# A change to a kernel

A Trainium2 kernel in raw Bass. Each change is traced through the code before it is run; then its result is given, and at the end why.

## The inputs

From the reference program:

~~~python
D_MODEL = 1024
BATCH = 1
SEQ = 128
DEPTH = 1
DEC_BATCH = 1
DEC_SEQ = 256
PAST_LEN = 128
GRID_W = 64
EPS = 1e-6
GLA_HEADS = 4
GLA_DK = 64
GLA_DV = 128
GLA_GATE_RANK = 16
GLA_GATE_NORM = 16.0
GLA_CHUNK = 32
GLA_KEY_W = GLA_HEADS * GLA_DK
GLA_VAL_W = GLA_HEADS * GLA_DV
MLA_HEADS = 4
Q_LORA = 256
KV_LORA = 128
NOPE_DIM = 64
ROPE_DIM = 32
V_DIM = 128
QK_DIM = NOPE_DIM + ROPE_DIM
MLA_OUT_W = MLA_HEADS * V_DIM
ROPE_THETA = 10000.0
ATTN_BLOCK = 128
MIX_W = GLA_VAL_W + MLA_OUT_W
IN_WIDTHS = (GLA_KEY_W, GLA_KEY_W, GLA_VAL_W, GLA_VAL_W, GLA_GATE_RANK, GLA_GATE_RANK, Q_LORA, KV_LORA, ROPE_DIM)
D_IN = sum(IN_WIDTHS)
N_EXPERTS = 64
TOP_K = 8
N_GROUPS = 8
TOPK_GROUPS = 4
D_EXPERT = 256
ROUTED_SCALE = 2.5
MOE_BLOCK = 128
kernel_name = 'hybrid_gla_mla_moe_diffusion_step'
~~~

The reference program's inputs, by name, type and shape:

~~~text
x_prompt: float32 [1, 128, 1024]
x_sample: float32 [1, 256, 1024]
c: float32 [1, 1024]
state_gla_fwd: float32 [1, 1, 4, 64, 128]
state_gla_bwd: float32 [1, 1, 4, 64, 128]
cache_mla_ckv: float32 [1, 1, 128, 128]
cache_mla_krope: float32 [1, 1, 128, 32]
c_ctx: float32 [1024]
w_ada: float32 [1, 1024, 6144]
b_ada: float32 [1, 6144]
g_norm1: float32 [1, 1024]
g_norm2: float32 [1, 1024]
w_in: float32 [1, 1024, 1984]
w_gk_fwd: float32 [1, 16, 256]
b_gk_fwd: float32 [1, 256]
w_gk_bwd: float32 [1, 16, 256]
b_gk_bwd: float32 [1, 256]
g_gla_out: float32 [1, 128]
g_q_lora: float32 [1, 256]
w_uq: float32 [1, 256, 384]
g_kv_lora: float32 [1, 128]
w_ukv: float32 [1, 128, 768]
g_qk_q: float32 [1, 96]
g_qk_k: float32 [1, 96]
w_out: float32 [1, 1024, 1024]
w_router: float32 [1, 1024, 64]
b_router: float32 [1, 64]
w_exp_gate: float32 [1, 64, 1024, 256]
w_exp_up: float32 [1, 64, 1024, 256]
w_exp_down: float32 [1, 64, 256, 1024]
w_sh_gate: float32 [1, 1024, 256]
w_sh_up: float32 [1, 1024, 256]
w_sh_down: float32 [1, 256, 1024]
~~~

## The kernel

This version passes the check below. Parts that the changes do not touch are left out, as marked.

~~~python
from contextlib import ExitStack
import numpy as np
import concourse.bass as bass
from concourse import mybir
F32 = mybir.dt.float32
F32R = mybir.dt.float32r
BF16 = mybir.dt.bfloat16
I32 = mybir.dt.int32
ALU = mybir.AluOpType
ACT = mybir.ActivationFunctionType
AX = mybir.AxisListType
P = 128
# ... lines 13 to 15 left out
TOK = NT * P
EPS = 1e-6
GH, GDK, GDV = 4, 64, 128
MH, NOPE, ROPE, VD = 4, 64, 32, 128
QK = NOPE + ROPE
# ... lines 21 to 38 left out
def shape_constants():
    i = np.arange(P)
    ident = np.eye(P, dtype=np.float32)
    before = (i[:, None] <= i[None, :]).astype(np.float32)
    after = (i[:, None] >= i[None, :]).astype(np.float32)
# ... lines 44 to 46 left out
    pos = np.arange(2 * P)
    ang = np.stack([(pos // GRID_W)[:, None] * freq, (pos % GRID_W)[:, None] * freq], 1)
# ... lines 49 to 64 left out
    step = np.broadcast_to(SLOT * np.arange(TOK // SLOT), (P, TOK // SLOT))
    four = np.broadcast_to(4 * np.arange(NOVER // 4), (P, NOVER // 4))
    token = np.broadcast_to((TOK - np.arange(TOK)).astype(np.float32), (P, TOK))
    mine = (i[:, None] // QTR == (np.arange(2 * QPU) % QPU)[None, :]).astype(np.float32)
    number = TOK - i[:, None] - P * np.arange(NT)[None, :]
# ... lines 70 to 74 left out
for _n, _w in (("ident", P), ("before", P), ("after", P), ("strict", P), ("cos", 2 * ROPE), ("sin", 2 * ROPE),
               ("slot", PAIR), ("earlier", NG * NG), ("ones", P), ("token", TOK), ("mine", 2 * QPU), ("number", NT),
               ("over", NOVER), ("percol", 1), ("minus", NE), ("rankof", QMAIN), ("qoff", QMAIN + QOVER),
               ("step", TOK // SLOT), ("four", NOVER // 4)):
# ... lines 79 to 86 left out
for _n, _w in (("g_gla_out", GDV), ("g_q_lora", QL), ("g_kv_lora", KL), ("g_qk_q", QK), ("g_qk_k", QK), ("b_router", NE)):
# ... lines 88 to 94 left out
def build(nc, A, O):
    ctx = ExitStack()
    with ctx:
# ... lines 98 to 105 left out
        prob = at("prob", 10, [P, MH, TOK])
        cqT = at("cqT", 16, [P, 2, TOK])
        ckvnT = at("ckvnT", 19, [P, 4 * P])
        hT = at("hT", 22, [P, NC, TOK])
        probT = at("probT", 22, [P, MH, NT, P])
        prob0 = at("prob0", 28, [P, MH, P])
        prob0T = at("prob0T", 30, [P, MH, P])
# ... lines 113 to 116 left out
        key = at("key", 58.875, [P, 4, MH, QK])
        qry = at("qry", 64.875, [P, NT, MH, QK])
        keyT = at("keyT", 69.375, [QK, MH, 4 * P])
        qryT = at("qryT", 77.375, [QK, MH, TOK])
# ... lines 121 to 130 left out
        decay_p = at("decay_p", 94, [P, 4, TOK])
        decay_m = at("decay_m", 100, [P, 4, TOK])
        kend = at("kend", 106, [P, 4, 2, P])
        kendT = at("kendT", 110, [P, 4, 2, P])
        attn = at("attn", 114, [P, 2, 2, 2, P])
        state0 = at("state0", 118, [P, 2, 2, GDV])
        state1 = at("state1", 120, [P, 4, 2, GDV])
        ada1 = at("ada1", 156, [P, NC, 2, 512])
        ada2 = [at("ada2a", 156, [P, 2 * D]), at("ada2b", 179, [P, 2 * D])]
        w_uq = at("w_uq", 164, [P, 2, MH * QK])
# ... lines 141 to 145 left out
        qkT = at("qkT", 199, [P, 4, TOK])
# ... lines 147 to 149 left out
        sq2 = at("sq2", 34, [P, 4 * MH * QK])
# ... lines 151 to 185 left out
        lrT = at("lrT", 7.5, [32, TOK])
# ... lines 187 to 191 left out
        nmax, psum_p, rden = sm(NT, MH), sm(NT, MH), sm(NT, MH)
        gsm = sm(3, 12)
        gex = sm(3, 12)
        gtot = sm(2, NT)
        gqs = at("gqs", 9.0, [P, QK])
# ... lines 197 to 203 stand in the diff
        S = {n: sem(n) for n in names}
        ada1_in = [sem(f"ada1_in{k}") for k in range(NC)]
        ada2_in = [sem(f"ada2_in{k}") for k in range(2)]
        gt1 = at("gt1", 164, [P, 2, D])
        add2 = at("add2", 172, [P, 2, D])
# ... lines 209 to 214 left out
        h2T = at("h2T", 62, [P, NC, TOK])
# ... lines 216 to 235 left out
        place = at("place", 193, [P, 2, TOK], F32R)
# ... lines 237 to 247 left out
        h2_dram = nc.dram_tensor("h2_spill", [TOK, D], F32, kind="Internal").ap()
# ... lines 249 to 270 left out
        cmpc = rtile(TOK // SLOT)
# ... lines 272 to 294 left out
        misc = (["lrT"] + [f"z{k}" for k in range(4)] + ["ckvT", "cqT0", "cqT1"]
                + [f"kv{t}{n}" for t in range(4) for n in range(2)] + [f"qm{t}" for t in range(NT)]
                + [f"keyT{h}" for h in range(MH)] + [f"qryT{h}" for h in range(MH)]
                + ["A00", "A01", "kendT0", "kendT1", "U0", "U1", "p0T", "o0"] + [f"p1T{h}" for h in range(MH)]
                + ["A10", "A11", "pv0", "pv1", "o1", "mT00", "mT01"] + [f"p2T{h}" for h in range(MH)]
# ... lines 300 to 305 stand in the diff
        wo = [f"wo{t}{n}" for t in range(NT) for n in range(2)] + [f"sg{t}" for t in range(NT)]
        wo_no = {n: k for k, n in enumerate(wo)}
        hr = [f"{n}{t}{x}" for t in range(NT) for n, x in (("h", 0), ("h", 1), ("r", ""))] \
            + [f"sa{t}" for t in range(NT)] + [f"sd{t}{n}" for t in range(NT) for n in range(2)]
        hr_no = {n: k for k, n in enumerate(hr)}
        NADA = 16
        def mbank(n, w=512):
            return ps[:, 5 + misc_no[n] % 3, 0:w]
# ... lines 314 to 323 left out
        def _(sp):
            def load(dst, src, s, n=16):
                sp.dma_start(dst, src).then_inc(S[s], n)
            load(keep[:], A["c_keep"], "consts_in")
            load(x_sb[:, 0, :], A["x_prompt"][0], "x_in")
            load(x_sb[:, 1:3, :], A["x_sample"][0].rearrange("(t p) d -> p t d", p=P), "x_in")
            load(cols[:, 0:44], A["c_cols"], "cols_in")
            w_ada = rows_pc(A["w_ada"][0], 6 * D)
            w_in = A["w_in"][0].rearrange("(c p) n -> p c n", p=P)
            low, high = slice(0, NC // 2), slice(NC // 2, NC)
            for h in range(2):
                for c in range(NC):
                    if h:
                        sp.wait_ge(S["ada1_used"], c + 1)
# ... lines 338 to 344 left out
            load(tconst[:], A["c_trunk"], "consts_in")
            load(rows[:], A["c_rows"].partition_broadcast(P), "consts_in")
            load(wgk[:], A["c_wgk"], "consts_in")
            load(krope[:, 3, :], A["cache_mla_krope"][0, 0], "cache_in")
            load(ckvn[:, 3, :], A["cache_mla_ckv"][0, 0], "cache_in")
            load(w_v[:], w_in[:, :, 512:1024], "w_v_in")
            load(w_g[:], w_in[:, :, 1024:1536], "w_g_in")
            sp.wait_ge(S["ada1_used"], 2 * NC)
            load(w_uq[:], A["w_uq"][0].rearrange("(p c) n -> p c n", c=2), "w_u_in")
            load(w_ukv[:], A["w_ukv"][0], "w_u_in")
            bias = A["b_ada"][0:1, 2 * D:].rearrange("a (j n m) -> a j n m", n=4, m=512)
# ... lines 356 to 358 left out
            for n in range(2):
                load(g2m[32 * n:32 * n + 2], A["g_norm2"][0:1, n * 512:(n + 1) * 512].partition_broadcast(2), "brow_in")
            for k in range(NADA):
# ... lines 362 to 365 left out
                if k == 7:
                    sp.wait_ge(S["proj_done"], proj_no["qk3"] + 1)
                    load(state0[:, 0], A["state_gla_fwd"][0, 0].rearrange("(b h) k v -> (h k) b v", h=2), "state_in")
                    load(state0[:, 1], A["state_gla_bwd"][0, 0].rearrange("(b h) k v -> (h k) b v", h=2), "state_in")
                    sp.wait_ge(S["ckv_ready"], 1)
# ... lines 371 to 373 left out
            load(w_out[:], rows_pc(A["w_out"][0], D), "w_out_in")
# ... lines 375 to 379 left out
            sp.wait_ge(S["out_done"], 32)
            load(x1[:, 0, :], A["x_prompt"][0], "x10_in")
            sp.wait_ge(S["mod_out"], 16 * 8)
            for s in range(2):
                load(gt1[:, s], mod_dram[0, s:s + 1].partition_broadcast(P), "gt1_in")
# ... lines 385 to 391 stand in the diff
            sp.dma_start(x1[:, 1:3, :], A["x_sample"][0].rearrange("(t p) d -> p t d", p=P)).then_inc(S["x1_in"], 16)
            sp.wait_ge(S["misc_done"], misc_no["o2"] + 1)
            sp.wait_ge(S["out_done"], 64)
            sp.dma_start(w_router[:], rows_pc(A["w_router"][0], NE)).then_inc(S["w_router_in"], 16)
            for s in range(2):
# ... lines 397 to 405 left out
            def gate_of(e):
                return A["w_exp_gate"][0, e].rearrange("(p c) n -> p c n", c=NC)
            def up_of(e):
                return A["w_exp_up"][0, e].rearrange("(p c) n -> p c n", c=NC)
            def down_of(e):
                return A["w_exp_down"][0, e].rearrange("(p c) n -> p c n", c=2)
# ... lines 412 to 414 left out
            sp.dma_start(w_shgu[:, 0], rows_pc(A["w_sh_gate"][0], DE)).then_inc(S["shgu_in"], 16)
            sp.dma_start(w_shgu[:, 1], rows_pc(A["w_sh_up"][0], DE)).then_inc(S["shgu_in"], 16)
            sp.dma_start(late[:], A["c_late"]).then_inc(S["late_in"], 16)
# ... lines 418 to 421 left out
            sp.dma_start(w_shd[:], A["w_sh_down"][0].rearrange("(p c) n -> p c n", c=2)).then_inc(S["shd_in"], 16)
# ... lines 423 to 449 left out
        @block.tensor
        def _(pe):
            def mm(out, l, r, first, last):
                return nc.tensor.matmul(out, l, r, start=first, stop=last)
# ... lines 454 to 460 stand in the diff
                if k >= 4:
                    pe.wait_ge(S["proj_sb"], k - 3)
                return pbank(n)
            ada_next = [0]
# ... lines 465 to 479 left out
            def ada1_piece(h, c):
# ... lines 481 to 485 left out
                last.then_inc(S["ada1_used"], 1)
# ... lines 487 to 502 left out
            def qk_rows(k, cs=range(NC)):
                if cs[0] == 0 and k:
                    pe.wait_ge(S["lr_sb"], NT)
                o = (open_proj(f"qk{k}") if cs[0] == 0 else pbank(f"qk{k}"))[:, 0:TOK]
# ... lines 507 to 549 left out
            for k in range(4):
                qk_rows(k, second if k == 0 else range(NC))
                if k == 0:
                    pe.wait_ge(S["lr_sb"], NT)
                    o = open_misc("lrT")
                    for t in range(NT):
                        last = nc.tensor.transpose(o[0:32, t * P:(t + 1) * P], lrM[:, t, :], ident)
                    last.then_inc(S["misc_done"], 1)
# ... lines 558 to 564 stand in the diff
                        mm(o[:, 0:TOK], wgk[:, g // 2, g % 2, :], lrT[:], True, True).then_inc(S["misc_done"], 1)
                    pe.wait_ge(S["ckv_ready"], 1)
                    pe.wait_ge(S["cache_in"], 32)
                    o = open_misc("ckvT")
                    for t in range(4):
                        last = nc.tensor.transpose(o[:, t * P:(t + 1) * P], ckvn[:, t, :], ident)
                    last.then_inc(S["misc_done"], 1)
                    pe.wait_ge(S["cqn_ready"], 1)
                    for c in range(2):
                        o = open_misc(f"cqT{c}")
                        for t in range(NT):
                            last = nc.tensor.transpose(o[:, t * P:(t + 1) * P], mla[:, t, c:QL:2], ident)
                        last.then_inc(S["misc_done"], 1)
                    ada()
            pe.wait_ge(S["w_v_in"], 16)
# ... lines 580 to 592 stand in the diff
                    last = mm(o[:, 0:MH * QK], cqT[:, c, t * P:(t + 1) * P], w_uq[:, c, :], c == 0, c == 1)
                last.then_inc(S["misc_done"], 1)
            ada()
            for t in (1, 2):
                token_rows(f"v{t}", t, w_v)
# ... lines 598 to 603 left out
            for h in range(MH):
                o = open_misc(f"keyT{h}")
                for t in range(4):
                    last = nc.tensor.transpose(o[0:QK, t * P:(t + 1) * P], key[:, t, h, :], ident)
                last.then_inc(S["misc_done"], 1)
            pe.wait_ge(S["qry_ready"], 1)
            for h in range(MH):
                o = open_misc(f"qryT{h}")
                for t in range(NT):
                    last = nc.tensor.transpose(o[0:QK, t * P:(t + 1) * P], qry[:, t, h, :], ident)
# ... lines 614 to 620 stand in the diff
            last.then_inc(S["proj_done"], 1)
            def scores(t):
                for h in range(MH):
                    o = open_proj(f"s{t}{h}")
                    mm(o[:, 0:TOK], qryT[:, h, t * P:(t + 1) * P], keyT[:, h, P:], True, True).then_inc(S["proj_done"], 1)
            def gla_scores(t):
                o = [open_misc(f"A{t}{par}") for par in range(2)]
# ... lines 628 to 630 left out
                        for par in range(2):
                            r = slice(par * GDK, (par + 1) * GDK)
                            last[par] = mm(o[par][:, (hh * 2 + d) * P:(hh * 2 + d + 1) * P],
                                           decay_m[r, d * 2 + hh, t * P:(t + 1) * P],
                                           decay_p[r, d * 2 + hh, t * P:(t + 1) * P], True, True)
# ... lines 636 to 642 stand in the diff
                for h in range(GH):
                    oh = o[:, h * GDV:(h + 1) * GDV]
                    for d in range(2):
                        last = mm(oh, attn[:, h % 2, h // 2, d, :], v_sb[:, t, h * GDV:(h + 1) * GDV], d == 0, not t and d == 1)
                    if t:
                        for d in range(2):
                            last = mm(oh, decay_p[:, d * 2 + h // 2, t * P:(t + 1) * P], stateP[:, t - 1, d, h, :], False, d == 1)
                last.then_inc(S["misc_done"], 1)
            def prob_t(t):
                for h in range(MH):
                    o = open_misc(f"p{t}T{h}")
                    pe.wait_ge(S["prob_ready"], 4 + (t - 1) * MH + h + 1)
                    for k in range(NT):
# ... lines 656 to 662 stand in the diff
                        last = mm(o[:, h * VD:(h + 1) * VD], probT[:, h, k, :], val[:, 1 + k, h, :], k == 0, k == NT - 1)
                last.then_inc(S["misc_done"], 1)
            scores(1)
            pe.wait_ge(S["qe_ready"], 1)
            gla_scores(0)
            pe.wait_ge(S["kend_ready"], 1)
            for n in range(2):
                o = open_misc(f"kendT{n}")
# ... lines 671 to 677 stand in the diff
                for m in range(2):
                    k = 2 * n + m
                    for h in range(GH):
                        r = h % 2 * GDK
                        last = mm(o[r:r + GDK, (m * 2 + h // 2) * GDV:(m * 2 + h // 2 + 1) * GDV],
                                  kendT[:, k, h // 2, r:r + GDK], v_sb[:, combos[k][1], h * GDV:(h + 1) * GDV], True, True)
                last.then_inc(S["misc_done"], 1)
            pe.wait_ge(S["prob_ready"], 4)
            o = open_misc("p0T")
            for h in range(MH):
                last = nc.tensor.transpose(o[:, h * P:(h + 1) * P], prob0[:, h, :], ident)
            last.then_inc(S["misc_done"], 1)
# ... lines 690 to 696 stand in the diff
            last.then_inc(S["misc_done"], 1)
            def mixed_t(t):
                pe.wait_ge(S["mix_done"], t + 1)
                for n in range(2):
                    o = open_misc(f"mT{t}{n}")
                    for c in range(4):
                        last = nc.tensor.transpose(o[:, c * P:(c + 1) * P], mixed[:, t, 4 * n + c::NC], ident)
                    last.then_inc(S["misc_done"], 1)
# ... lines 705 to 711 stand in the diff
                        pe.wait_ge(S["proj_sb"], proj_no["s21"] + 1)
                    else:
                        pe.wait_ge(S["wo_sb"], k - 2)
                o = wbank(f"wo{t}{n}")
                for c in cs:
# ... lines 717 to 800 left out
            o = open_misc("pos")
# ... lines 802 to 804 left out
            last.then_inc(S["misc_done"], 1)
            o = open_misc("key")
# ... lines 807 to 809 left out
            for t in range(NT):
                mm(o[0:NE, NE:NE + 2], maskb[:, t, :], countb, t == 0, False)
            mm(o[0:NE, NE:NE + 2], lc("minus")[0:1], ident[0:1, 0:2], False, True).then_inc(S["misc_done"], 1)
            shared_up(1, range(6, NC))
            pe.wait_ge(S["ownm_ready"], 1)
# ... lines 815 to 821 stand in the diff
                    pe.wait_ge(S["weight_ready"], NT)
                for t in range(NT):
                    last = nc.tensor.transpose(o[0:NE, t * P:(t + 1) * P], z[:, t, :], ident)
# ... lines 825 to 831 stand in the diff
                    last = mm(o[:, t * QMAIN:(t + 1) * QMAIN], z[0:NE, t, :], ownm[0:NE], True, True)
                last.then_inc(S["misc_done"], 1)
            pe.wait_ge(S["cnt_sb"], 1)
            o = open_misc("start")
            mm(o[0:NE, 0:1], strict[0:NE, 0:NE], ntile[0:NE], True, True).then_inc(S["misc_done"], 1)
# ... lines 837 to 844 left out
            o = open_misc("overR")
            mm(o[0:1, 0:NOVER], lc("percol")[0:NE], owner[0:NE], True, True)
            mm(o[0:1, NOVER:NOVER + 1], ntile[0:NE], ones[0:NE, 0:1], True, True).then_inc(S["misc_done"], 1)
# ... lines 848 to 853 left out
            last.then_inc(S["misc_done"], 1)
            o = open_misc("overK")
# ... lines 856 to 858 left out
            last.then_inc(S["misc_done"], 1)
# ... lines 860 to 911 left out
                    last.then_inc(S["scat_done"], 1)
            def scaled(k, unit, opens):
                n, t = last_order[k]
                return mm(ps[:, last_bank[k], :], place[:, unit, t * P:(t + 1) * P].bitcast(F32),
                          yscaled[:, min(t, 1), n * 512:(n + 1) * 512], opens, not opens)
# ... lines 917 to 923 stand in the diff
                pe.wait_ge(xg_in[half], 16)
                for n in range(2):
                    tokens_t(half, n)
            pe.wait_ge(S["hr_sb"], len(hr))
            n_pairs = pe.value_load(jobs[0:1, NJOB:NJOB + 1], min_val=NMAIN // 2, max_val=NUNIT // 2)
# ... lines 929 to 976 left out
        def _(act):
# ... lines 978 to 983 left out
            def root(v, t, r):
                roots[0] += 1
                act.wait_ge(S["rn_in"], roots[0])
                own(nc.scalar.activation(t, v, ACT.Ln))
                nc.scalar.activation(r, t, ACT.Exp, scale=-0.5).then_inc(S["rn_out"], 1)
            def take(n, out, w=512, rowsn=P, scale=None):
                act.wait_ge(S["proj_done"], proj_no[n] + 1)
                i = pbank(n, w)[0:rowsn]
                if scale is None:
                    nc.scalar.copy(out, i).then_inc(S["proj_sb"], 1)
                else:
                    nc.scalar.mul(out, i, scale).then_inc(S["proj_sb"], 1)
# ... lines 996 to 1002 left out
            act.sem_inc(S["rn_ln"], 1)
            root(v1, t1, r1)
            for c in range(NC):
                act.wait_ge(S["xT_done"], c + 1)
                nc.scalar.copy(hT[:, c, :], ps[:, 4 + c % 4, 0:TOK]).then_inc(S["xT_sb"], 1)
            for t in range(NT):
                act.wait_ge(S["proj_done"], proj_no[f"mla{t}"] + 1)
                nc.scalar.copy(lrM[:, t, :], pbank(f"mla{t}")[:, 0:32]).then_inc(S["lr_sb"], 1)
                nc.scalar.copy(mla[:, t, :], pbank(f"mla{t}")[:, 32:448]).then_inc(S["proj_sb"], 1)
            act.wait_ge(S["proj_sb"], NT)
            for t in range(NT):
                own(nc.scalar.activation(sq[:, 0:QL], mla[:, t, 0:QL], ACT.Square, accum_out=ss2[:, 0, t:t + 1]))
                own(nc.scalar.activation(sq[:, 0:KL], mla[:, t, QL:QL + KL], ACT.Square, accum_out=ss2[:, 1, t:t + 1]))
            act.sem_inc(S["rn_ln"], 1)
# ... lines 1017 to 1023 stand in the diff
            for k in range(2, 4):
                take(f"qk{k}", qkT[:, k, :], TOK)
            act.wait_ge(S["gate_d"], 1)
            nc.scalar.activation(gex, gsm, ACT.Exp, scale=1.0 / GATE_NORM).then_inc(S["decay_ready"], 1)
# ... lines 1028 to 1030 left out
            take("v0", v_sb[:, 0, :])
            root(vk, tk, rk)
            take("v1", v_sb[:, 1, :])
            root(vq, tq, rq)
            take("v2", v_sb[:, 2, :])
# ... lines 1036 to 1038 left out
            nc.scalar.preload_act_table_set("natural_log_exp_and_others")
            act.wait_ge(S["max_ready"], 1)
            for h in range(MH):
                i = nc.scalar.activation(prob0[:, h, :], pbank("s0")[:, h * P:(h + 1) * P], ACT.Exp,
                                         bias=nmax[:, 0, h:h + 1], accum_out=psum_p[:, 0, h:h + 1])
# ... lines 1044 to 1059 stand in the diff
                if t == 2:
                    act.wait_ge(S["x1_half"], 1)
                    nc.scalar.activation(sq3[:, 0:512], x1[:, t, 0:512], ACT.Square, accum_out=ssa).then_inc(S["sq_half"], 1)
                h = slice(512 if t == 2 else 0, D)
                act.wait_ge(S["x1_ready"], t + 1)
# ... lines 1065 to 1067 left out
            def h2_take(t):
                for n in range(1 if t == 2 else 2):
                    act.wait_ge(S["hr_done"], hr_no[f"h{t}{n}"] + 1)
                    nc.scalar.copy(h2T[:, 4 * n:4 * n + 4, t * P:(t + 1) * P],
# ... lines 1072 to 1082 left out
            def shared_turned(t):
                act.wait_ge(S["hr_done"], hr_no[f"sa{t}"] + 1)
                nc.scalar.copy(sh_aT[t][:].rearrange("p f j -> p (f j)"), hbank(f"sa{t}", 2 * P)).then_inc(S["hr_sb"], 1)
            def shared_out(t):
                act.wait_ge(S["h2_out"], 16 * NT)
                for n in range(2):
                    act.wait_ge(S["hr_done"], hr_no[f"sd{t}{n}"] + 1)
                    nc.scalar.copy(acc[:, t, n * 512:(n + 1) * 512], hbank(f"sd{t}{n}")).then_inc(S["hr_sb"], 1)
# ... lines 1091 to 1116 left out
            def take_turned(p, half):
# ... lines 1118 to 1120 left out
                nc.scalar.copy(ast[:].rearrange("p f s -> p (f s)"), ps[:, 3, 0:2 * P]).then_inc(S["ast_ready"], 1)
            def high_y(p, half):
                u = 2 * p + half
                act.wait_ge(S["scat_done"], 6 * u + 6)
                for n in range(2):
                    act.wait_ge(S["y_done"], 2 * u + n + 3)
                    nc.scalar.copy(ys[:, 0, n * 512:(n + 1) * 512], ps[:, 1 + n, :]).then_inc(S["yh_done"], 1)
            def tokens(p, half):
                act.wait_ge(S["xt_done"], 4 * p + 2 * half + 1)
                nc.scalar.copy(xs[:, 0:4, half * P:(half + 1) * P], ps[:, 4 + 2 * half, :].rearrange("p (c s) -> p c s", c=4))\
# ... lines 1131 to 1152 left out
        def _(dve):
# ... lines 1154 to 1160 left out
            def root(v, t, r, last=None):
                roots[0] += 1
                dve.wait_ge(S["rn_out"], roots[0])
# ... lines 1164 to 1167 left out
            def take(n):
                dve.wait_ge(S["misc_done"], misc_no[n] + 1)
                return mbank(n)
            def freed(i):
                i.then_inc(S["misc_sb"], 1)
# ... lines 1173 to 1184 left out
            V.memset(ps[:, 4, TOK:], 0.0)
# ... lines 1186 to 1190 left out
            dve.wait_ge(S["rn_ln"], 1)
            V.tensor_scalar(v1, ss1, 1.0 / D, EPS, ALU.mult, ALU.add).then_inc(S["rn_in"], 1)
# ... lines 1193 to 1196 left out
            for h in range(2):
                dve.wait_ge(S["ada1_used"], NC * (h + 1))
# ... lines 1199 to 1209 left out
                for c in range(a, b):
                    dve.wait_ge(S["xT_sb"], c + 1)
                    for s, x, y in ((0, 0, P), (1, P, TOK)):
# ... lines 1213 to 1215 left out
            dve.wait_ge(S["rn_ln"], 2)
            own(V.tensor_scalar(v2[:, 0, :], ss2[:, 0, :], 1.0 / QL, EPS, ALU.mult, ALU.add))
            V.tensor_scalar(v2[:, 1, :], ss2[:, 1, :], 1.0 / KL, EPS, ALU.mult, ALU.add).then_inc(S["rn_in"], 1)
            dve.wait_ge(S["rn_in"], 2)
            i = take("lrT")
            freed(V.tensor_copy(lrT[:], i[0:32, 0:TOK]))
# ... lines 1222 to 1226 left out
            last.then_inc(S["ckv_ready"], 1)
# ... lines 1228 to 1230 left out
            last.then_inc(S["cqn_ready"], 1)
            dve.wait_ge(S["proj_done"], proj_no["mla2"] + 1)
            for k in range(4):
                i = take(f"z{k}")
                freed(V.tensor_scalar(decay_m[:, k, :], i[:, 0:TOK], gkcol[:, k:k + 1], None, ALU.add))
            i = take("ckvT")
            freed(V.tensor_copy(ckvnT[:], i))
            for c in range(2):
                i = take(f"cqT{c}")
                freed(V.tensor_copy(cqT[:, c, :], i[:, 0:TOK]))
            own(V.tensor_scalar(gqs[:], row("g_qk_q"), QK ** -0.5, None, ALU.mult))
            dve.wait_ge(S["gate_l"], 1)
# ... lines 1243 to 1251 left out
            V.tensor_copy(gsm[:, 2, :].unsqueeze(2), seg_p[:, :, P - 1:P]).then_inc(S["gate_e"], 1)
            dve.wait_ge(S["gate_e"], 1)
# ... lines 1254 to 1259 left out
            V.tensor_tensor(seg_m, seg_p, seg_p[:, :, mid:mid + 1].to_broadcast([P, 12, P]), ALU.subtract)\
                .then_inc(S["gate_d"], 1)
            for t in range(4):
                for n in range(2):
                    i = take(f"kv{t}{n}")[:, 0:384].rearrange("p (h w) -> p h w", w=NOPE + VD)
                    V.tensor_copy(key[:, t, 2 * n:2 * n + 2, 0:NOPE], i[:, :, 0:NOPE])
                    freed(V.tensor_copy(val[:, t, 2 * n:2 * n + 2, :], i[:, :, NOPE:]))
            for t in range(NT):
                i = take(f"qm{t}")
                freed(V.tensor_copy(qry[:, t].rearrange("p h w -> p (h w)"), i[:, 0:MH * QK]))
# ... lines 1270 to 1276 left out
            def qk_norm(z, n, ss, v, t, r, gain, first):
                w = z[:].rearrange("p t h w -> p (t h) w")
                q = sq2[:, 0:n * MH * QK].rearrange("p (a w) -> p a w", w=QK)
                own(V.tensor_tensor(q, w, w, ALU.mult))
                own(V.tensor_reduce(ss.rearrange("p t h -> p (t h)"), q, AX.X, ALU.add))
                V.tensor_scalar(v, ss, 1.0 / QK, EPS, ALU.mult, ALU.add).then_inc(S["rn_in"], 1)
                root(v, t, r)
                own(V.tensor_tensor(w, w, r.rearrange("p t h -> p (t h)").unsqueeze(2).to_broadcast([P, n * MH, QK]), ALU.mult))
                own(V.tensor_tensor(w, w, gain.unsqueeze(1).to_broadcast([P, n * MH, QK]), ALU.mult))
# ... lines 1286 to 1296 left out
                                               s[:, :, half, :].unsqueeze(1).to_broadcast([P, MH, 2, ROPE // 4]), ALU.mult)
                    own(last)
                    own(V.tensor_tensor(rot, a, b, ALU.add))
            dve.wait_ge(S["krope_ready"], 1)
            qk_norm(key, 4, ssk, vk, tk, rk, row("g_qk_k"), True)
# ... lines 1302 to 1307 stand in the diff
                    last = V.tensor_scalar(kend[:, k, b, :], decay_m[:, d * 2 + b, t * P:(t + 1) * P],
                                           gex[:, 1, d * 6 + b * 3 + t:d * 6 + b * 3 + t + 1], None, ALU.mult)
            last.then_inc(S["kend_ready"], 1)
            def g(kind, d, b, t):
                k = d * 6 + b * 3 + t
                return gex[:, kind, k:k + 1]
            dve.wait_ge(S["state_in"], 32)
            dve.wait_ge(S["zero_ready"], 1)
            for d in range(2):
                near = 1 if d == 0 else 2
                for b in range(2):
                    for hh in range(2):
# ... lines 1320 to 1331 stand in the diff
                .then_inc(S["max_ready"], 1)
            def maxima(t, heads=range(MH)):
                for h in heads:
                    dve.wait_ge(S["proj_done"], proj_no[f"s{t}{h}"] + 1)
                    V.tensor_reduce(nmax[:, t, h:h + 1], pbank(f"s{t}{h}", TOK), AX.X, ALU.max, negate=True)\
                        .then_inc(S["max_ready"], 1)
            def gla_masks(t):
                if t:
                    dve.wait_ge(S["misc_done"], misc_no[f"o{t - 1}"] + 1)
                m = tc("before")[:, 0:1]
                for par in range(2):
                    i = take(f"A{t}{par}").rearrange("p (a d j) -> p a d j", a=2, d=2)
                    masks = tconst[:, TCW["before"][0]:TCW["before"][0] + 2 * P].rearrange("p (d j) -> p d j", d=2)
                    freed(V.tensor_tensor(attn[:, par], i, masks.unsqueeze(1).to_broadcast([P, 2, 2, P]), ALU.mult))
            def gla_take(t):
                i = take(f"o{t}")
                freed(V.tensor_copy(mixed[:, t, 0:512], i))
            def prob_take(t):
                if t == 2:
                    dve.wait_ge(S["misc_done"], misc_no["pv1"] + 1)
                for h in range(MH):
                    i = take(f"p{t}T{h}")
                    freed(V.tensor_copy(probT[:, h].rearrange("p k q -> p (k q)"), i[:, 0:TOK]))
            def pv_take(t):
                dve.wait_ge(S["prob_ready"], MH + t * MH)
                own(V.reciprocal(rden[:, t, :], psum_p[:, t, :]))
                i = take(f"pv{t}").rearrange("p (h w) -> p h w", h=MH)
# ... lines 1359 to 1372 stand in the diff
            def mixed_take(t):
                for n in range(2):
                    i = take(f"mT{t}{n}").rearrange("p (c j) -> p c j", c=4)
# ... lines 1376 to 1392 stand in the diff
                    own(V.scalar_tensor_tensor(state1[:, 2 + d, b, :], state0[:, d, b, :], g(2, d, b, near), state1[:, 2 + d, b, :],
                                               ALU.mult, ALU.add))
                    for hh in range(2):
                        r = slice(hh * GDK, (hh + 1) * GDK)
                        last = V.tensor_scalar(stateP[r, far - 1, d, 2 * b + hh, :], state1[r, 2 + d, b, :], g(0, d, b, far)[r], None, ALU.mult)
# ... lines 1398 to 1434 left out
            def norm2(t):
# ... lines 1436 to 1441 left out
                V.tensor_scalar(v3[:, t:t + 1], ss3[:, t:t + 1], 1.0 / D, va if t == 2 else EPS, ALU.mult, ALU.add).then_inc(S["rn_in"], 1)
# ... lines 1443 to 1525 left out
                V.tensor_tensor(sh_a[t][:], wbank(f"sg{t}")[:, DE:], sh_sil[:], ALU.mult).then_inc(S["wo_sb"], 1)
                dve.wait_ge(S["wo_sb"], wo_no[f"sg{t}"] + 1)
                dve.sem_inc(S["sh_a_ready"], 1)
            i = take("pos")
            freed(V.scalar_tensor_tensor(posp, i[:, 0:NT * NE].rearrange("p (t e) -> p t e", t=NT), 1.0, picked, ALU.add, ALU.mult))
# ... lines 1531 to 1543 stand in the diff
            freed(V.tensor_copy(poT[0:NE].rearrange("p t j -> p (t j)"), i[0:NE, 0:TOK]))
            i = take("tabG")
            freed(V.tensor_copy(gaT[0:NE].rearrange("p t j -> p (t j)"), i[0:NE, 0:TOK]))
            V.tensor_scalar(wide[0:NE], rank[0:NE], float(WIDE), float(QTR), ALU.is_lt, ALU.mult)
            own(V.tensor_scalar(narrow[0:NE], rank[0:NE], float(NE - WIDE), float(QTR), ALU.is_ge, ALU.mult))
# ... lines 1549 to 1554 left out
            i = take("tabJ")
            off = lc("qoff").unsqueeze(1)
            freed(V.scalar_tensor_tensor(posq[:, :, 0:QMAIN], i[:, 0:NT * QMAIN].rearrange("p (t j) -> p t j", t=NT), -1.0,
                                         off[:, :, 0:QMAIN].to_broadcast([P, NT, QMAIN]), ALU.add, ALU.subtract))
            def gates(i, a, b):
                i = i[:, 0:NT * (b - a) * QPU].rearrange("p (t u j) -> p t u j", t=NT, j=QPU)
                own(V.tensor_copy(gmov[:, :, a:b, 0:QPU], i))
                freed(V.tensor_tensor(gmov[:, :, a:b, QPU:2 * QPU], i, gmov[:].bitcast(F32)[:, :, a:b, 0:QPU], ALU.subtract))
            V.memset(gmov[:, :, 0:NUNIT, 2 * QPU + 1:].bitcast(F32), 0.0)
            V.tensor_copy(gmov[:, :, 0:NUNIT, 2 * QPU:2 * QPU + 1], number.unsqueeze(2).unsqueeze(3).to_broadcast([P, NT, NUNIT, 1]))
            gates(take("tabK"), 0, NMAIN)
# ... lines 1566 to 1570 left out
            def gate_slots(p):
                dve.wait_ge(S["gates_done"], p + 1)
                o = ps[:, 2 if isinstance(p, int) else 3, PAIR:PAIR + 2 * GCOL].rearrange("p (k g) -> p k g", k=2)
                V.tensor_scalar(slot_row[:].unsqueeze(2), o[:, :, 2 * QPU:2 * QPU + 1], -1.0, float(TOK), ALU.mult, ALU.add).then_inc(S["row_ready"], 1)
                V.tensor_copy(next_slots[:, 0:2].unsqueeze(2), o[:, :, 2 * QPU:2 * QPU + 1])
# ... lines 1576 to 1588 stand in the diff
            own(V.tensor_scalar(owner2[0:NE], ov, end[0:NE], None, ALU.is_lt))
            own(V.tensor_tensor(owner[0:NE], owner[0:NE], owner2[0:NE], ALU.mult))
            own(V.tensor_scalar(offs[0:NE], ov, base[0:NE], -float(SLOT), ALU.subtract, ALU.mult))
            V.scalar_tensor_tensor(offs[0:NE], offs[0:NE], cap[0:NE], owner[0:NE], ALU.subtract, ALU.mult).then_inc(S["owner_ready"], 1)
# ... lines 1593 to 1599 stand in the diff
            i = take("overJ")
            V.memset(posq[:, :, QMAIN + QOVER:], -1.0)
            freed(V.scalar_tensor_tensor(posq[:, :, QMAIN:QMAIN + QOVER], i[:, 0:NT * QOVER].rearrange("p (t j) -> p t j", t=NT), -1.0,
# ... lines 1603 to 1611 stand in the diff
                dve.wait_ge(S["next_ready"], p + 1)
                V.tensor_copy(slots, next_slots).then_inc(S["slots_done"], 1)
                dve.wait_ge(S["slots_done"], p + 1)
            def places(k):
                V.tensor_scalar(place[:, k, :], token, gtok[:, k:k + 1], None, ALU.is_equal).then_inc(S["place_ready"], 1)
# ... lines 1617 to 1698 left out
        def _(pool):
            G = nc.gpsimd
            pool.wait_ge(S["ada1_used"], 2 * NC)
# ... lines 1702 to 1708 left out
            for t in range(4):
                i = G.tensor_copy(key[:, t, :, NOPE:], krope[:, t, :].unsqueeze(1).to_broadcast([P, MH, ROPE]))
# ... lines 1711 to 1720 left out
            def gather(p):
                pool.wait_ge(S["row_ready"], p + 1)
                pool.sem_inc(S["row_taken"], 1)
                for half in range(2):
                    G.indirect_dma_start(xg[:, half], None, h2_dram, bass.IndirectOffsetOnAxis(ap=slot_row[:, half:half + 1], axis=0),
                                         bounds_check=TOK - 1, oob_is_err=False)\
# ... lines 1727 to 1742 left out
def kernel(**inputs):
# ... lines 1744 to 1766 left out
    A = {n: nc.dram_tensor(f"in_{n}", v.shape, _mybir.dt.from_np(v.dtype), kind="ExternalInput").ap()
         for n, v in arrays.items()}
    O = {n: nc.dram_tensor(f"out_{n}", s, _mybir.dt.float32, kind="ExternalOutput").ap() for n, s in _OUTS}
    build(nc, A, O)
    r = _run(nc, [{f"in_{n}": v for n, v in arrays.items()}], core_ids=[0])
    return tuple(r.results[0][f"out_{n}"] for n, _ in _OUTS)
~~~

## The check

Each version is built for the chip and then run in the instruction-level simulator with its race detector on. The run must end, and the outputs must be finite and agree with the reference within bounds. A version can fail by a data race, a semaphore race, a deadlock, NaN or inf, wrong values, a read of memory that it has not written, or a refusal by the build. The simulator fills memory that was never written with NaN and refuses most reads of bytes that still belong to an earlier tile. The race detector takes semaphore waits and drains, with what follows from them, as order. Queue order serves between TensorE's matmuls and transposes, except in the row-tile case below; on another engine it does not order a compute instruction's write after an earlier compute instruction's read, whatever the distance. It also counts as data races, when nothing orders them, two engines on one PSUM bank and 32-partition quadrant, reads included; two matmuls from different row tiles of one tiling mode into one bank and quadrant; and two Pool instructions in which different Q7 cores both read or both write the same 16 partitions, the cores being counted from each operand's start partition. A wait on an engine's compute instruction covers its earlier compute instructions. Most reads of SBUF or PSUM bytes last written under another tensor's name are refused, padding included.

## Change 1, to the kernel above

~~~diff
--- before.py
+++ after.py
@@ -197,7 +197,7 @@
         ps = ctx.enter_context(nc.psum_tensor("ps", [P, 8, 512], F32))
         names = ("consts_in x_in cols_in w_mla_in w_qk_in w_v_in w_g_in w_u_in cache_in state_in brow_in bank0_zero modrow_zero "
                  "w_out_in silu_ready mod1_sb modT_done xn_ready h_ready xT_done xT_sb proj_done proj_sb "
-                 "ada1_used misc_done misc_sb rn_in rn_ln rn_out cqn_ready ckv_ready gate_e gate_l gate_d "
+                 "ada1_used misc_done misc_sb misc_act rn_in rn_ln rn_out cqn_ready ckv_ready gate_e gate_l gate_d "
                  "decay_ready qe_ready kend_ready smp_ready krope_ready key_ready qry_ready max_ready prob_ready "
                  "silu_g mix_ready ada2_done ada2_sb dve_chain act_chain pool_chain out_done zero_ready w_mla2_in w_qk2_in mod_cols mod_out gt1_in nm_in x10_in wo_done wo_sb hr_done hr_sb "
                  "mix_done lr_sb").split()
@@ -300,6 +300,11 @@
                 + ["A20", "A21", "pv2", "mT10", "mT11", "o2", "mT20", "mT21"]
                 + ["pos", "key", "tabR", "tabP", "tabG", "tabJ", "tabK", "start", "overR", "overJ", "overK"])
         misc_no = {n: k for k, n in enumerate(misc)}
+        act_misc = ("kendT0", "kendT1", "U0", "U1", "p0T")
+        freed_no, freed_all = {}, 0
+        for n in misc:
+            freed_all += n not in act_misc
+            freed_no[n] = freed_all
         proj = ([f"mla{t}" for t in range(NT)] + [f"qk{k}" for k in range(4)] + [f"v{t}" for t in range(NT)]
                 + [f"g{t}" for t in range(NT)] + ["s0"] + [f"s{t}{h}" for t in (1, 2) for h in range(MH)])
         proj_no = {n: k for k, n in enumerate(proj)}
@@ -385,7 +390,7 @@
             for s in range(2):
                 load(add2[:, s], mod_dram[1, s:s + 1].partition_broadcast(P), "nm_in")
                 load(mul2[s][:], mod_dram[2, s:s + 1].partition_broadcast(P), "nm_in")
-            sp.wait_ge(S["misc_sb"], misc_no["U1"] + 1)
+            sp.wait_ge(S["misc_act"], 4)
             for d, name in ((0, "new_fwd"), (1, "new_bwd")):
                 sp.dma_start(O[name][0, 0].rearrange("(b h) k v -> (h k) b v", h=2), state1[:, d]).then_inc(S["out_done"], 16)
             sp.wait_ge(S["misc_done"], misc_no["pv2"] + 1)
@@ -454,7 +459,10 @@
             def open_misc(n):
                 k = misc_no[n]
                 if k >= 3:
-                    pe.wait_ge(S["misc_sb"], k - 2)
+                    if misc[k - 3] in act_misc:
+                        pe.wait_ge(S["misc_act"], act_misc.index(misc[k - 3]) + 1)
+                    else:
+                        pe.wait_ge(S["misc_sb"], freed_no[misc[k - 3]])
                 return mbank(n)
             def open_proj(n):
                 k = proj_no[n]
@@ -558,7 +566,7 @@
                 if k > 1:
                     ada()
                 if k == 1:
-                    pe.wait_ge(S["misc_sb"], misc_no["lrT"] + 1)
+                    pe.wait_ge(S["misc_sb"], freed_no["lrT"])
                     pe.wait_ge(S["consts_in"], 64)
                     for g in range(4):
                         o = open_misc(f"z{g}")
@@ -580,13 +588,13 @@
             token_rows("v0", 0, w_v)
             ada(2)
             pe.wait_ge(S["w_u_in"], 32)
-            pe.wait_ge(S["misc_sb"], misc_no["ckvT"] + 1)
+            pe.wait_ge(S["misc_sb"], freed_no["ckvT"])
             for t in range(4):
                 for n in range(2):
                     o = open_misc(f"kv{t}{n}")
                     mm(o[:, 0:384], ckvnT[:, t * P:(t + 1) * P], w_ukv[:, n * 384:(n + 1) * 384], True, True)\
                         .then_inc(S["misc_done"], 1)
-            pe.wait_ge(S["misc_sb"], misc_no["cqT1"] + 1)
+            pe.wait_ge(S["misc_sb"], freed_no["cqT1"])
             for t in range(NT):
                 o = open_misc(f"qm{t}")
                 for c in range(2):
@@ -614,7 +622,7 @@
                 last.then_inc(S["misc_done"], 1)
             ada(2)
             token_rows("g2", 2, w_g)
-            pe.wait_ge(S["misc_sb"], misc_no["qryT3"] + 1)
+            pe.wait_ge(S["misc_sb"], freed_no["qryT3"])
             o = open_proj("s0")
             for h in range(MH):
                 last = mm(o[:, h * P:(h + 1) * P], qryT[:, h, 0:P], keyT[:, h, 0:P], True, True)
@@ -636,7 +644,7 @@
                 for par in range(2):
                     last[par].then_inc(S["misc_done"], 1)
             def gla_out(t):
-                pe.wait_ge(S["misc_sb"], misc_no[f"A{t}1"] + 1)
+                pe.wait_ge(S["misc_sb"], freed_no[f"A{t}1"])
                 if t:
                     pe.wait_ge(S["smp_ready"], 2)
                 o = open_misc(f"o{t}")
@@ -656,7 +664,7 @@
                         last = nc.tensor.transpose(o[:, k * P:(k + 1) * P], prob[:, h, k * P:(k + 1) * P], ident)
                     last.then_inc(S["misc_done"], 1)
             def prob_v(t):
-                pe.wait_ge(S["misc_sb"], misc_no[f"p{t}T3"] + 1)
+                pe.wait_ge(S["misc_sb"], freed_no[f"p{t}T3"])
                 o = open_misc(f"pv{t}")
                 for h in range(MH):
                     for k in range(NT):
@@ -671,7 +679,7 @@
                 for m in range(4):
                     last = nc.tensor.transpose(o[:, m * P:(m + 1) * P], kend[:, 2 * n + m // 2, m % 2, :], ident)
                 last.then_inc(S["misc_done"], 1)
-            pe.wait_ge(S["misc_sb"], misc_no["kendT1"] + 1)
+            pe.wait_ge(S["misc_act"], 2)
             pe.wait_ge(S["proj_sb"], proj_no["v2"] + 1)
             for n in range(2):
                 o = open_misc(f"U{n}")
@@ -690,7 +698,7 @@
             gla_out(0)
             prob_t(1)
             gla_scores(1)
-            pe.wait_ge(S["misc_sb"], misc_no["p0T"] + 1)
+            pe.wait_ge(S["misc_act"], 5)
             o = open_misc("pv0")
             for h in range(MH):
                 last = mm(o[:, h * VD:(h + 1) * VD], prob0T[:, h, :], val[:, 0, h, :], True, True)
@@ -705,7 +713,7 @@
             def out_half(t, n, cs=range(NC)):
                 k = wo_no[f"wo{t}{n}"]
                 if cs[0] == 0:
-                    pe.wait_ge(S["misc_sb"], misc_no[f"mT{t}1"] + 1)
+                    pe.wait_ge(S["misc_sb"], freed_no[f"mT{t}1"])
                     if k == 0:
                         pe.wait_ge(S["ada2_sb"], 2)
                     elif k < 3:
@@ -815,7 +823,7 @@
             o = open_misc("tabR")
             mm(o[0:1, 0:NE].rearrange("p (u j) -> p u j", j=2), lc("percol")[0:NE],
                ownm[0:NE].rearrange("e (u q) -> e u q", q=QPU)[:, :, 0::QPU - 1], True, True).then_inc(S["misc_done"], 1)
-            pe.wait_ge(S["misc_sb"], misc_no["pos"] + 1)
+            pe.wait_ge(S["misc_sb"], freed_no["pos"])
             for n, z in (("tabP", posp), ("tabG", weight)):
                 o = open_misc(n)
                 if n == "tabG":
@@ -825,7 +833,7 @@
                 last.then_inc(S["misc_done"], 1)
             shared_turn(0)
             shared_up(2, range(3))
-            pe.wait_ge(S["misc_sb"], misc_no["tabG"] + 1)
+            pe.wait_ge(S["misc_sb"], freed_no["tabG"])
             for n, z in (("tabJ", poT), ("tabK", gaT)):
                 o = open_misc(n)
                 for t in range(NT):
@@ -917,7 +925,7 @@
             shared_down(2)
             pe.wait_ge(S["tables_ready"], 1)
             pe.wait_ge(S["wo_sb"], len(wo))
-            pe.wait_ge(S["misc_sb"], len(misc))
+            pe.wait_ge(S["misc_sb"], freed_all)
             pe.sem_inc(S["turned"], 1)
             pe.sem_inc(S["y_done"], 2)
             for half in range(2):
@@ -1017,7 +1025,7 @@
             root(v2, t2, r2)
             for k in range(2):
                 take(f"qk{k}", qkT[:, k, :], TOK, P, GDK ** -0.5)
-            act.wait_ge(S["misc_sb"], misc_no["z3"] + 1)
+            act.wait_ge(S["misc_sb"], freed_no["z3"])
             own(nc.scalar.activation(decay_p[:], decay_m[:], ACT.Abs))
             own(nc.scalar.activation(decay_p[:], decay_p[:], ACT.Exp, scale=-1.0))
             nc.scalar.activation(decay_p[:], decay_p[:], ACT.Ln, bias=1.0).then_inc(S["gate_l"], 1)
@@ -1044,16 +1052,26 @@
                 i.then_inc(S["prob_ready"], 1)
             act.wait_ge(S["prob_ready"], MH)
             act.sem_inc(S["proj_sb"], 1)
+            def gla_copy(n, out):
+                act.wait_ge(S["misc_done"], misc_no[n] + 1)
+                nc.scalar.copy(out, mbank(n)).then_inc(S["misc_act"], 1)
             for t in (1, 2):
                 if t == 2:
                     act.wait_ge(S["misc_done"], misc_no["p1T3"] + 1)
                 for h in range(MH):
+                    if t == 1 and h == 3:
+                        for n in range(2):
+                            gla_copy(f"kendT{n}", kendT[:, 2 * n:2 * n + 2].rearrange("p k b j -> p (k b j)"))
                     act.wait_ge(S["max_ready"], 1 + (t - 1) * MH + h + 1)
                     nc.scalar.activation(prob[:, h, :], pbank(f"s{t}{h}", TOK), ACT.Exp,
                                          bias=nmax[:, t, h:h + 1], accum_out=psum_p[:, t, h:h + 1])\
                         .then_inc(S["prob_ready"], 1)
                     act.wait_ge(S["prob_ready"], MH + (t - 1) * MH + h + 1)
                     act.sem_inc(S["proj_sb"], 1)
+                if t == 1:
+                    for n in range(2):
+                        gla_copy(f"U{n}", state1[:, 2 * n:2 * n + 2].rearrange("p k b j -> p (k b j)"))
+                    gla_copy("p0T", prob0T[:].rearrange("p h q -> p (h q)"))
                 root(vo[:, t - 1], to[:, t - 1], ro[:, t - 1])
             root(vo[:, 2], to[:, 2], ro[:, 2])
             def norm2(t):
@@ -1302,6 +1320,12 @@
             dve.sem_inc(S["key_ready"], 1)
             qk_norm(qry, NT, ssq, vq, tq, rq, gqs[:], False)
             dve.sem_inc(S["qry_ready"], 1)
+            for h in range(MH):
+                i = take(f"keyT{h}")
+                freed(V.tensor_copy(keyT[:, h, :], i[0:QK, :]))
+            for h in range(MH):
+                i = take(f"qryT{h}")
+                freed(V.tensor_copy(qryT[:, h, :], i[0:QK, 0:TOK]))
             dve.wait_ge(S["qe_ready"], 1)
             for k, (d, t) in enumerate(combos):
                 for b in range(2):
@@ -1320,12 +1344,6 @@
                         r = slice(hh * GDK, (hh + 1) * GDK)
                         last = V.tensor_scalar(stateP[r, near - 1, d, 2 * b + hh, :], state0[r, d, b, :], g(0, d, b, near)[r], None, ALU.mult)
             own(last)
-            for h in range(MH):
-                i = take(f"keyT{h}")
-                freed(V.tensor_copy(keyT[:, h, :], i[0:QK, :]))
-            for h in range(MH):
-                i = take(f"qryT{h}")
-                freed(V.tensor_copy(qryT[:, h, :], i[0:QK, 0:TOK]))
             mod_rows(1)
             dve.wait_ge(S["proj_done"], proj_no["s0"] + 1)
             V.tensor_reduce(nmax[:, 0, :], pbank("s0").rearrange("p (h k) -> p h k", h=MH), AX.X, ALU.max, negate=True)\
@@ -1359,14 +1377,14 @@
                 freed(V.tensor_tensor(mixed[:, t, 512:].rearrange("p (h w) -> p h w", h=MH), i,
                                       rden[:, t, :].unsqueeze(2).to_broadcast([P, MH, VD]), ALU.mult))
             def mix_a(t):
-                dve.wait_ge(S["misc_sb"], misc_no[f"o{t}"] + 1)
+                dve.wait_ge(S["misc_sb"], freed_no[f"o{t}"])
                 own(V.tensor_tensor(osq[:], mixed[:, t, 0:512], mixed[:, t, 0:512], ALU.mult))
                 own(V.tensor_reduce(sso[:, t, :], osq[:].rearrange("p (h w) -> p h w", h=GH), AX.X, ALU.add))
                 V.tensor_scalar(vo[:, t], sso[:, t], 1.0 / GDV, EPS, ALU.mult, ALU.add).then_inc(S["rn_in"], 1)
             def mix_b(t):
                 root(vo[:, t], to[:, t], ro[:, t])
                 dve.wait_ge(S["mix_ready"], t + 1)
-                dve.wait_ge(S["misc_sb"], misc_no[f"pv{t}"] + 1)
+                dve.wait_ge(S["misc_sb"], freed_no[f"pv{t}"])
                 og = mixed[:, t, 0:512].rearrange("p (h w) -> p h w", h=GH)
                 own(V.tensor_tensor(og, og, ro[:, t, :].unsqueeze(2).to_broadcast([P, GH, GDV]), ALU.mult))
                 V.tensor_tensor(mixed[:, t, 0:512], mixed[:, t, 0:512], g_sb[:, t, :], ALU.mult).then_inc(S["mix_done"], 1)
@@ -1376,17 +1394,9 @@
                     freed(V.tensor_copy(mixedT[:, 4 * n:4 * n + 4, t % 2 * P:(t % 2 + 1) * P], i))
             maxima(1)
             gla_masks(0)
-            for n in range(2):
-                i = take(f"kendT{n}")
-                freed(V.tensor_copy(kendT[:, 2 * n:2 * n + 2].rearrange("p k b j -> p (k b j)"), i))
-            for n in range(2):
-                i = take(f"U{n}")
-                freed(V.tensor_copy(state1[:, 2 * n:2 * n + 2].rearrange("p k b j -> p (k b j)"), i))
-            i = take("p0T")
-            freed(V.tensor_copy(prob0T[:].rearrange("p h q -> p (h q)"), i))
             gla_take(0)
             prob_take(1)
-            dve.wait_ge(S["misc_sb"], misc_no["U1"] + 1)
+            dve.wait_ge(S["misc_act"], 4)
             def far_state(d):
                 near, far = (1, 2) if d == 0 else (2, 1)
                 for b in range(2):
@@ -1531,13 +1541,13 @@
             i = take("key")
             own(V.tensor_copy(ncol[0:NE], i[0:NE, NE:NE + 2]))
             freed(V.tensor_scalar(kcmp[0:NE], i[0:NE, 0:NE], ncol[0:NE, 0:1], None, ALU.is_gt))
-            dve.wait_ge(S["misc_sb"], misc_no["key"] + 1)
+            dve.wait_ge(S["misc_sb"], freed_no["key"])
             own(V.tensor_reduce(rank[0:NE], kcmp[0:NE], AX.X, ALU.add))
             V.tensor_scalar(ownm[0:NE], lc("rankof")[0:NE], rank[0:NE], None, ALU.is_equal).then_inc(S["ownm_ready"], 1)
             weights(2, NT)
             i = take("tabR")
             freed(V.tensor_copy(jobs[0:1, 0:NE], i[0:1, 0:NE]))
-            dve.wait_ge(S["misc_sb"], misc_no["tabR"] + 1)
+            dve.wait_ge(S["misc_sb"], freed_no["tabR"])
             dve.sem_inc(S["jobs_ready"], 1)
             shared_act(0)
             i = take("tabP")
@@ -1576,13 +1586,13 @@
                 V.tensor_tensor(gtmp, o[:, :, 0:2 * QPU], mine.unsqueeze(1).to_broadcast([P, 2, 2 * QPU]), ALU.mult).then_inc(S["gtmp_ready"], 1)
                 dve.wait_ge(S["gtmp_ready"], p + 1)
                 V.tensor_reduce(next_slots[:, 2:4], gtmp, AX.X, ALU.add).then_inc(S["next_ready"], 1)
-            dve.wait_ge(S["misc_sb"], misc_no["tabK"] + 1)
+            dve.wait_ge(S["misc_sb"], freed_no["tabK"])
             picks(0)
             gate_slots(0)
             shared_act(2)
             i = take("start")
             freed(V.tensor_copy(base[0:NE], i[0:NE, 0:1]))
-            dve.wait_ge(S["misc_sb"], misc_no["start"] + 1)
+            dve.wait_ge(S["misc_sb"], freed_no["start"])
             ov = lc("over")[0:NE]
             own(V.tensor_tensor(end[0:NE], base[0:NE], ntile[0:NE], ALU.add))
             own(V.tensor_scalar(owner[0:NE], ov, base[0:NE], None, ALU.is_ge))
@@ -1593,7 +1603,7 @@
             i = take("overR")
             own(V.tensor_copy(jobs[0:1, NE:NJOB], i[0:1, 0:NOVER]))
             freed(V.tensor_scalar(pcmp[0:1], lc("four")[0:1], i[0:1, NOVER:NOVER + 1], None, ALU.is_lt))
-            dve.wait_ge(S["misc_sb"], misc_no["overR"] + 1)
+            dve.wait_ge(S["misc_sb"], freed_no["overR"])
             own(V.tensor_reduce(pcount[0:1], pcmp[0:1], AX.X, ALU.add))
             own(V.tensor_scalar(jobs[0:1, NJOB:NJOB + 1], pcount[0:1], float(NMAIN // 2), None, ALU.add))
             own(V.tensor_scalar(jobs[0:1, NJOB + 1:NJOB + 2], pcount[0:1], float(NMAIN // 2 - 1), None, ALU.add))
@@ -1603,9 +1613,9 @@
                                          off[:, :, QMAIN:].to_broadcast([P, NT, QOVER]), ALU.add, ALU.subtract))
             V.memset(gmov[:, :, NUNIT:, :].bitcast(F32), 0.0)
             gates(take("overK"), NMAIN, NUNIT)
-            dve.wait_ge(S["misc_sb"], misc_no["overK"] + 1)
+            dve.wait_ge(S["misc_sb"], freed_no["overK"])
             dve.sem_inc(S["tables_ready"], 1)
-            dve.wait_ge(S["misc_sb"], len(misc))
+            dve.wait_ge(S["misc_sb"], freed_all)
             dve.sem_inc(S["shared_done"], 1)
             V.memset(place[:].bitcast(F32), 0.0).then_inc(S["zeroed"], 1)
             def take_slots(p):
~~~

### Trace

1. Hunks in order.
 - New semaphore `misc_act`.
 - `act_misc` names five misc tiles; `freed_no` counts the tiles up to each name that are not in it; `freed_all` is the total.
 - The SP wait before the `state1` output becomes `misc_act` 4.
 - `open_misc` picks `misc_act` or `misc_sb` by tile k-3.
 - PE waits on lrT, ckvT, cqT1, qryT3, A{t}1, p{t}T3, mT, pos and tabG are renumbered; those on kendT1 and p0T become `misc_act` 2 and 5; the final wait is `freed_all`.
 - The ACT wait on z3 is renumbered; `gla_copy` moves five PSUM evacuations to ACT, writing `kendT`, `state1` and `prob0T`.
 - DVE takes `keyT`/`qryT` before `qe_ready` instead of after the state block, loses the five copies, waits `misc_act` 4 before `far_state`, and its other waits are renumbered.

2. Numbering. From A00 the list is A00, A01, kendT0, kendT1, U0, U1, p0T, o0, p1T0..3, A10, A11, pv0. Tiles before kendT0 keep `freed_no` = `misc_no` + 1; kendT0 to p0T hold the value of A01; o0 is one above it, which is `misc_no["o0"] + 1 - 5`. DVE still frees the other tiles in list order (keyT, qryT, A00, A01, then o0, p1T), so each count names the right release. ACT increments in the order kendT0, kendT1, U0, U1, p0T, which is the tuple's order. Closed by `freed_all += n not in act_misc`.

3. Ring of three banks, `5 + misc_no[n] % 3`. Waits at open:
 - kendT0 on qryT3 and kendT1 on A00, both `misc_sb`; U0 on A01, `misc_sb`.
 - U1 on kendT0, `misc_act` 1; p0T on kendT1, 2; o0 on U0, 3; p1T0 on U1, 4; p1T1 on p0T, 5.
 - p1T2 on o0, p1T3 on p1T0, A10 on p1T1, all `misc_sb` again.

 Could ACT and DVE read one bank at once? The Trainium skill's PSUM page says reads against reads collide too. ACT reads kendT0 only after `misc_done`, whose PE instruction followed the wait for DVE's release of qryT3. DVE reads o0 only after PE waited for `misc_act` 3. Each bank handover passes through a PE wait, so no pair is left open.

4. Does ACT stopping before head 3 close a cycle? ACT there has finished prob0 and s10 to s12, and waits for kendT0.
 - PE gets past `scores(1)`: s13 has proj number 17 and waits `proj_sb` 14, which ACT raised after prob0.
 - A00 and A01 need `qe_ready` and released qryT tiles; kendT0 needs `kend_ready`, which DVE raised before `maxima(1)`.
 - kendT1 needs A00 released, by `gla_masks(0)` after `maxima(1)`. The maximum for s13 waits `proj_done` and not ACT's exponential, so DVE reaches the mask.

 ACT then copies both kendT tiles (`misc_act` 2) and does head 3 with `max_ready` 5. No cycle here.

5. Next trips. PE passes `misc_act` 2, waits for v2 (`proj_sb` 10, long met), writes U0 and U1, then p0T once `prob_ready` is 4. ACT copies U0, U1, p0T, reaching 5. PE writes o0 after 3, p1T0 after 4 and p1T1 after 5. Only then does ACT enter `root(vo[:, 0])`, which needs DVE's `mix_a(0)`, hence o0; o0 needs only copies that ACT has already issued. ACT waits for p1T3 at t=2; PE's four p1 transposes need `prob_ready` 5 to 8, already raised in trip 1, and DVE's `prob_take(1)` releases, with `gla_take(0)` before it. The DVE `misc_act` 4 wait comes after `prob_take(1)` and is met. The last misc wait, `freed_all`, equals len(misc) minus 5, the number DVE releases.

6. Visibility of the ACT-written bytes.
 - `kendT`: U reads it after `misc_act` 2.
 - `prob0T`: pv0 reads it after 5.
 - `state1`: DVE's `far_state` reads and overwrites `state1[:, 2 + d]` after 4; the SP output of `state1[:, d]` also waits for 4, and those two reach different halves.

 `misc_act` has one incrementing engine, so no other increment can satisfy those waits. The semaphore is attached to the copy itself, which the skill's PSUM page requires for completion.

7. Older accesses beneath the new ACT writes. `prob0T` sits at 30 to 32 KiB, inside `hT` (22 to 34). DVE modified `hT` and PE read it in projections; the p0T transpose comes later on PE, and ACT waits for its `misc_done`, so those accesses are ordered transitively. ACT's own early writes of `hT` went through `xT_sb` to DVE and then PE. `kendT` at 110 to 114 and `state1` at 120 to 124 have no other printed occupant; some allocations are left out. Still, before kendT ACT holds `max_ready` 4, covering DVE's work before that maximum, and a PE completion covering earlier PE reads. The mask running then writes `attn` at 114 to 118, beside `kendT` and not in it.

8. Later overwriting: does any DVE write follow ACT's without order? `probT` ends at 28 KiB, below `prob0`. Later reuse of `kendT` or `prob0T` follows PE's U or pv0 reads, which follow ACT. DVE's `state1` update has the explicit wait. No gap is visible.

9. Moved keyT block. Could DVE wait for a PE product that needs the `kend` or state work now behind it? PE's keyT transposes come after the v rows; key readiness was signalled before this block, and qryT waits `qry_ready`, just raised. keyT3 needs keyT0 released, which DVE does at once. The printed waits up to qryT3 ask for neither `kend_ready`, `state_in` nor stateP. `keyT` (69.375 to 77.375) and `qryT` (to 83.375) miss `key`, `qry` (ends 69.375), `sq2`, `decay_p`, `decay_m` and `kend`. So dropping `qe_ready` in front exposes no printed overlap; lines 121 to 130 hold allocations that cannot be inspected. `kend` still follows `qe_ready`, and stateP still follows `state_in` and `zero_ready`.

10. Legality. `nc.scalar.copy` reads one 512-word fp32 PSUM bank into 512 contiguous SBUF words; `[:, 2n:2n+2]` of `[P, 4, 2, 128]` flattens to 512, and `prob0T` is 4 × 128. ScalarE may read PSUM. The Trainium skill's ScalarE page lists copy as filler in every table set, so the exponentials around it keep their table. `mbank` and `misc_no` are in the enclosing scope. One semaphore is added; the total cannot be formed with name lists left out.

11. Remaining risk: a `misc_sb` wait in a left-out line still numbered by `misc_no` would be up to five too high. Every printed one past p0T is converted, including mix_a, mix_b, out_half, tabR, start, overR and overK. No printed line shows a failure.

12. Weighing: no race, cycle or wrong count was found. The riskiest new access is ACT reading U0 and p0T in banks shared with DVE's o0 and p1T1; it is closed by `pe.wait_ge(S["misc_act"], act_misc.index(misc[k - 3]) + 1)`. The likeliest hidden failure would be an unseen allocation under the moved `keyT` writes. The forecast is a pass.

Verdict before the run: it passes the check (chance of passing: 86 in 100).

### Result

The version passed the check. It also gave the right result on a Trainium2 chip.

## Why change 1 passed

A near version deadlocked:

~~~text
DeadlockException: Deadlock detected!
simulate(): machine quiescent with 54 timeline(s) still parked — deadlock:
  core 0 I-2390: parked on SemWait { wait: SyncWait { sync_type: semaphore, id: 127, ant_name: Some("rn_in"), wait_mode: sem_ge_imm, wait_value: Some(5), wait_reg: None }, receive_overhead_ns: 8 }
  core 0 I-257: parked on SemWait { wait: SyncWait { sync_type: semaphore, id: 126, ant_name: Some("misc_act"), wait_mode: sem_ge_imm, wait_value: Some(4), wait_reg: None }, receive_overhead_ns: 0 }
[cut]
~~~

From that version to this one:

~~~diff
--- before.py
+++ after.py
@@ -1058,7 +1058,4 @@
             for t in (1, 2):
                 if t == 2:
-                    for n in range(2):
-                        gla_copy(f"U{n}", state1[:, 2 * n:2 * n + 2].rearrange("p k b j -> p (k b j)"))
-                    gla_copy("p0T", prob0T[:].rearrange("p h q -> p (h q)"))
                     act.wait_ge(S["misc_done"], misc_no["p1T3"] + 1)
                 for h in range(MH):
@@ -1072,4 +1069,8 @@
                     act.wait_ge(S["prob_ready"], MH + (t - 1) * MH + h + 1)
                     act.sem_inc(S["proj_sb"], 1)
+                if t == 1:
+                    for n in range(2):
+                        gla_copy(f"U{n}", state1[:, 2 * n:2 * n + 2].rearrange("p k b j -> p (k b j)"))
+                    gla_copy("p0T", prob0T[:].rearrange("p h q -> p (h q)"))
                 root(vo[:, t - 1], to[:, t - 1], ro[:, t - 1])
             root(vo[:, 2], to[:, 2], ro[:, 2])
~~~

The tightest point is ACT's queue order. At the end of trip t=1 ACT calls `root(vo[:, t - 1], to[:, t - 1], ro[:, t - 1])`, its fifth root, which waits for `rn_in` 5. DVE raises that in `mix_a(0)`, after `freed_no["o0"]`. PE opens o0 only after `misc_act` 3, the copy of U0. So the copy of U0 must stand before that root. Those of U1 and p0T must too: `mix_a(0)` needs `gla_take(0)`, which `prob_take(1)` follows at once, and PE opens p1T0 and p1T1 only after `misc_act` 4 and 5. `if t == 1:` puts all three there.

The near version had them at the start of trip t=2, behind the root. There ACT parks on `rn_in` 5 with `misc_act` at 2; PE cannot open o0, `gla_take(0)` gets nothing, and `mix_a(0)` never runs. The printed part of the message agrees: one wait on `rn_in` at 5, and one on `misc_act` at 4. The second is likely SP's wait before the `state1` output, since DVE should stop earlier, at o0; the message does not name the engine.

The rule comes from the code and the message: an engine parked in a wait issues nothing behind it. Bank order holds through the `open_misc` waits, and data order through the separate waits on `misc_act` 2, 4 and 5; the increments are attached to the copies themselves, as the PSUM page requires.

The trace in hindsight. The forecast was right. Step 5 decided it: it saw that `root(vo[:, 0])` needs `mix_a(0)`, "hence o0", and that ACT has already issued the needed copies. The near version breaks that very order. Step 12 named a bank handover as the riskiest access; its closing line holds.



Steps 7, 8, 9 and 11 rested partly on left-out allocations and lines; the pass, with the race detector on, settles those doubts for this run. The chip result was also right.

To carry over. When PSUM evacuations move to another engine's in-order stream, check that each stands ahead of any wait there whose producer needs the bank that the evacuation frees. Follow the chain through the ring of banks back to that wait.
